# A change to a kernel

A Trainium2 kernel in Tile. Each change is traced through the code before it is run; then its result is given, and at the end why.

## The inputs

From the reference program:

~~~python
D_MODEL = 1024
BATCH = 1
SEQ = 2048
DEPTH = 1
CHUNK = 64
N_LEFT_CHUNKS = 8
BAND = (N_LEFT_CHUNKS + 1) * CHUNK
A_HEADS = 8
A_HEAD_DIM = 64
A_WIDTH = A_HEADS * A_HEAD_DIM
REL_CLIP = 256
B_HEADS = 8
B_HEAD_DIM = 64
B_WIDTH = B_HEADS * B_HEAD_DIM
IDX_HEADS = 8
IDX_DIM = 32
TOPK_MAX = 256
Q_BLOCK = 128
ROPE_THETA = 500000.0
ROT_DIM_B = B_HEAD_DIM // 4
ROT_DIM_IDX = IDX_DIM // 4
EPS = 1e-6
NEG = -1e30
SPLIT_SIZES = (
    A_WIDTH, A_WIDTH, A_WIDTH, A_WIDTH,
    B_WIDTH, B_HEAD_DIM, B_HEAD_DIM, B_WIDTH,
    IDX_HEADS * IDX_DIM, IDX_DIM, IDX_HEADS,
    D_MODEL, D_MODEL,
)
IN_WIDTH = sum(SPLIT_SIZES)
kernel_name = "hybrid_chunked_relpos_dsa_gated_block"
_drawn_inputs = setup_inputs
def setup_inputs(seed: int = 0) -> dict:
    key = jax.random.key(seed)
    ks = jax.random.split(key, 10)
    nrm = jax.random.normal
    return {
        "x": nrm(ks[0], (BATCH, SEQ, D_MODEL), jnp.float32),
        "norm_gain": 1.0 + 0.05 * nrm(ks[1], (DEPTH, D_MODEL), jnp.float32),
        "w_in": nrm(ks[2], (DEPTH, D_MODEL, IN_WIDTH), jnp.float32) * D_MODEL ** -0.5,
        "b_merge": 0.05 * nrm(ks[3], (DEPTH, 2, D_MODEL), jnp.float32),
        "rel_bias": 0.2 * nrm(ks[4], (DEPTH, A_HEADS, 2 * REL_CLIP + 1), jnp.float32),
        "w_branch_a": nrm(ks[5], (DEPTH, A_WIDTH, D_MODEL), jnp.float32) * A_WIDTH ** -0.5,
        "w_branch_b": nrm(ks[6], (DEPTH, B_WIDTH, D_MODEL), jnp.float32) * B_WIDTH ** -0.5,
        "w_out": nrm(ks[7], (DEPTH, D_MODEL, D_MODEL), jnp.float32) * D_MODEL ** -0.5,
        "final_norm_gain": 1.0 + 0.05 * nrm(ks[8], (D_MODEL,), jnp.float32),
    }
def setup_inputs(seed=0):
    import zlib
    import numpy as np
    out = dict(_drawn_inputs(seed))
    spreads = {}
    factors = {'norm_gain': 5.638, 'b_merge': 8.0, 'rel_bias': 8.0}
    for name, (base, spread) in spreads.items():
        noise = np.random.default_rng([zlib.crc32(name.encode()), seed]).standard_normal(out[name].shape)
        drawn = base * np.exp(spread * noise) if base else spread * noise
        out[name] = __import__('jax').numpy.asarray(drawn.astype(out[name].dtype))
    for name, factor in factors.items():
        out[name] = (out[name] * factor).astype(out[name].dtype)
    return out
~~~

## The kernel

This version passes the check below. Parts that the changes do not touch are left out, as marked.

~~~python
from contextlib import ExitStack
import concourse.bass as bass
import concourse.tile as tile
from concourse import mybir
from concourse._compat import with_exitstack
from concourse.masks import make_identity
F32 = mybir.dt.float32
F32R = mybir.dt.float32r
BF16 = mybir.dt.bfloat16
I32 = mybir.dt.int32
I16 = mybir.dt.int16
U16 = mybir.dt.uint16
I8 = mybir.dt.int8
AF = mybir.ActivationFunctionType
OP = mybir.AluOpType
PSUM = bass.MemoryType.PSUM
DRAM = bass.MemoryType.DRAM
S = 2048
D = 1024
KT = D // 128
NT = S // 128
NG = S // 512
H = 8
HD = 64
TOPK = 256
WT = 288
EPS = 1e-6
FAR = 1e30
LGC = 1.0
YB = {"a": 1, "b": 1}
EVERY, MODE = 3, 1
PFB = 1
EARLY = 400
KVO = 6
ROUNDS = 2
OPEN = 142
SGB, TYB = 1, 1
ACC3 = 99
BLOCKS = [2, 4, 5, 6, 7, 8, 9, 10, 11, 12, 13, 14, 15, 3]
PUMP = 4300
SQD = (2,)
FIRST = (2, 4)
SB, HB = 2, 3
WK, WAT = 5, 1
SPL, LEAD = 96, 8
CA_, CB_, TAILB = 26, 9, 260
NEWTON, HALVES = 3, 2
GATE, OFF = 1, 60.0
BI0 = 10
PH, AOF, ASP, BSP = 2, 1, 2, 4
WE = False
QUADS = "qb zb zb qb zb zb ka za za za za ka gb gb qa ga ga qa"
QB, CTB, WSB = 1, 2, 5
W2AT = (2, 0)
TPE, LOE = "gpsimd", "vector"
FMAX = 3.4028234663852886e38
OUT = -2e38
SLOTS = [2048, 1696, 1792, 1920]
PASSES = 8
FADE = 0.8
WIDE = 0.8
SEL0, TOL = 252.0, 4.0
UNITS = [(n, c) for n, k in (("zb", 4), ("za", 4), ("gb", 2), ("ga", 2), ("qb", 2), ("va", 2), ("ka", 2), ("qa", 2))
         for c in range(k)]
def quantile(p):
    from statistics import NormalDist
    return NormalDist().inv_cdf(p)
def tail(z):
    from statistics import NormalDist
    return 1.0 - NormalDist().cdf(z)
def f32(ap):
    return ap.bitcast(F32)
def pieces(n):
    w = [512] * (n // 512) + ([n % 512] if n % 512 else [])
    if len(w) > 1 and w[-1] < 256:
        w[-2:] = [w[-2] + w[-1] - 256, 256]
    return [(sum(w[:i]), w[i]) for i in range(len(w))]
@with_exitstack
def block_kernel(ctx: ExitStack, tc: tile.TileContext, io, dbg=None):
    nc = tc.nc
    x, out = io["x"], io["out"]
    def pool(name, **kw):
        if kw.get("space") != DRAM:
            kw["reuse_waits"] = "tile"
        return tc.tile_pool(name=name, bufs=kw.pop("bufs", 1), **kw)
    consts = ctx.enter_context(pool("consts"))
    dram = ctx.enter_context(pool("dram", space=DRAM))
    def scratch(name, shape, dt=F32):
        if dbg is not None and name in dbg:
            return nc.dram_tensor("dbg_" + name, shape, dt, kind="ExternalOutput").ap()
        return dram.tile(shape, dt, name=name)
# ... lines 92 to 103 left out
    sAD = [scratch(f"sAD{g}", [D, 512]) for g in range(NG)]
    sBD = [scratch(f"sBD{g}", [D, 512]) for g in range(NG)]
    biasD = [scratch(f"biasD{h}", [128, 640]) for h in range(H)]
    tD = scratch("tD", [NG, 128, KT, 512])
    mD = scratch("mD", [NG, 128, KT, 512])
    qD = [scratch(f"qD{u}", [3, 128, 512]) for u in range(len(UNITS))]
    ident = consts.tile([128, 128], F32, name="ident")
    make_identity(nc, ident)
    def rsqrt(pool_, v, tag, n=1):
        y = pool_.tile([128, n], I32, name=tag + "y", tag=tag + "y")
        a = pool_.tile([128, n], F32, name=tag + "a", tag=tag + "a")
# ... lines 115 to 127 left out
    xpool = phase_p.enter_context(pool("xT"))
    ev = phase_p.enter_context(pool("ev", bufs=2))
    a_st = phase_p.enter_context(ExitStack())
    apool = a_st.enter_context(pool("xA"))
    parts = {(s, h, z): (apool if s + h == 2 else xpool).tile([128, 4, 512], F32R, name=f"x{z}{s}{h}")
             for s in range(2) for h in range(2) for z in "hl"}
    class Rows:
        def __init__(self, s, z):
            self.halves = [parts[s, h, z] for h in range(2)]
        def __getitem__(self, i):
            return self.halves[i[1] // 4][(i[0], i[1] % 4) + tuple(i[2:])]
    xh, xl = ([Rows(s, z) for s in range(2)] for z in "hl")
    w_st = phase_p.enter_context(ExitStack())
    wpool = w_st.enter_context(pool("w", bufs=2))
    search_st = ExitStack()
    xpoolr = search_st.enter_context(pool("xTr", side="right"))
    bm = xpoolr.tile([128, 16], F32, name="bm")
    iw = xpoolr.tile([128, NT, H], F32, name="iw")
    ikT = xpoolr.tile([128, S], F32R, name="ikT")
    gcol = xpoolr.tile([128, KT], F32, name="gcol")
    roots = {g: xpoolr.tile([128, 512], F32, name=f"roots{g}") for g in (2, 3)}
    tk = search_st.enter_context(pool("tk", side="right"))
    psp = phase_p.enter_context(pool("psp", space=PSUM))
    SLOT = {0: 0, 1: 1, 2: 0, 3: 1}
    count_ = {}
    def rot(key, n):
        count_[key] = count_.get(key, -1) + 1
        return count_[key] % n
    wcur = {}
    stage = [(wpool, 2, 2)]
    def prep(u, gate=None, at=None):
        if (at or u) in wcur:
            return
        wt = wpool.tile([128, 2, KT, WT], F32R, name="wt", tag="wt")
        if UNITS[u][0] == "va":
            st = stage[-1][0].tile([128, KT, 32], F32, name="wst", tag="wst", bufs=stage[-1][2])
            nc.sync.dma_start(st, io["wV"][UNITS[u][1]])
            nc.scalar.activation(wt[:, 0, :, 256:288], st, AF.Copy)
            nc.gpsimd.tensor_tensor(wt[:, 1, :, 256:288], st, f32(wt[:, 0, :, 256:288]), op=OP.subtract)
        for c in range(2):
            pl, n, bufs = stage[-1]
            for k in range(0, KT, n):
                st = pl.tile([128, n, 128], F32, name="wst", tag="wst", bufs=bufs)
                if gate is not None:
                    nc.gpsimd.tensor_copy(st[:, 0, 0:1], gate)
                nc.sync.dma_start(st, io["wP"][u, c, :, k:k + n, :])
                hi = wt[:, 0, k:k + n, c * 128:(c + 1) * 128]
                nc.scalar.activation(hi, st, AF.Copy)
                nc.gpsimd.tensor_tensor(wt[:, 1, k:k + n, c * 128:(c + 1) * 128], st, f32(hi), op=OP.subtract)
        wcur[at or u] = wt
    def mm3(acc, pairs, first=True, last=True):
        n = len(pairs) * 3
        i = 0
        for (ah, al), (bh, bl) in pairs:
            for a, b in ((ah, bh), (ah, bl), (al, bh)):
                nc.tensor.matmul(acc, a, b, start=(first and i == 0), stop=(last and i == n - 1),
                                 **({} if first and last else {"skip_group_check": True}))
                i += 1
    ones = xpoolr.tile([128, 1], F32, name="ones")
    nc.gpsimd.memset(ones, 1.0)
    psl = search_st.enter_context(pool("psl", space=PSUM, side="right"))
    def split_x(s, k, src, root):
        nc.vector.scalar_tensor_tensor(src, src, gcol[:, k:k + 1], root, op0=OP.mult, op1=OP.mult)
        nc.scalar.activation(xh[s][:, k], src, AF.Copy)
        nc.vector.tensor_tensor(xl[s][:, k], src, f32(xh[s][:, k]), op=OP.subtract)
    with ExitStack() as ph:
        xp = ph.enter_context(pool("xp"))
        ps = ph.enter_context(pool("psx", space=PSUM))
        order = [2, 3, 0, 1]
        all_ = slice(0, 512)
        halves = (slice(0, 256), slice(256, 512))
        xw = wpool.tile([128, 2, KT, WT], F32R, name="xw", tag="wt")
        x32 = [f32(xw).rearrange("p a k n -> p (a k n)")[:, :KT * 512].rearrange("p (k n) -> p k n", k=KT),
               xp.tile([128, KT, 512], F32, name="x32")]
        w01 = wpool.tile([128, 2, KT, WT], F32R, name="w01", tag="wt")
        w2 = xp.tile([128, 2, KT, 128], F32R, name="w2")
        work = tk.tile([128, 4, 512], F32, name="work", tag="sc0")
        more = tk.tile([128, 3, 512], F32, name="more", tag="sc1")
# ... lines 206 to 208 left out
        ss = xp.tile([128, 16], F32, name="ss")
        def w_of(m):
            return (w2[:, 0], w2[:, 1]) if m == 2 else (w01[:, 0, :, m * 128:m * 128 + 128],
                                                        w01[:, 1, :, m * 128:m * 128 + 128])
        def load_x(i, k0, k1, c=all_):
            nc.sync.dma_start(x32[i % 2][:, k0:k1, c], io["xT"][order[i]][:, k0:k1, c])
        def load_w(m, k):
            st = xp.tile([128, 2, 128], F32, name="wis", tag="wis", bufs=6)
            nc.sync.dma_start(st, io["wI"][m][:, k:k + 2, :])
            hi, lo = (w[:, k:k + 2] for w in w_of(m))
            nc.scalar.activation(hi, st, AF.Copy)
            (nc.gpsimd if m else nc.vector).tensor_tensor(lo, st, f32(hi), op=OP.subtract)
        def split_u(i, c=all_):
            s, src = SLOT[order[i]], x32[i % 2]
            for k in range(KT):
                nc.scalar.activation(xh[s][:, k, c], src[:, k, c], AF.Copy, scale=gcol[:, k:k + 1])
                nc.vector.scalar_tensor_tensor(xl[s][:, k, c], src[:, k, c], gcol[:, k:k + 1], f32(xh[s][:, k, c]),
                                               op0=OP.mult, op1=OP.subtract)
        rows_ = {}
        def load_rows(i):
            for j in range(4):
                n = rot("rows", 9)
                t = 4 * order[i] + j
                pl, tag, bufs = ((tk, "gt", 2), (tk, "iqT", 2), (xp, "xr", 2), (xp, "e", 3))[min(n // 2, 3)]
                rows_[i, j] = pl.tile([128, D], F32, name="xrow", tag=tag, bufs=bufs)
                nc.sync.dma_start(rows_[i, j], x[t * 128:(t + 1) * 128, :])
        def squares(i):
            for j in range(4):
                xr = rows_.pop((i, j))
                if j % 2 and i in SQD:
                    nc.vector.tensor_tensor_reduce(xr, xr, xr, 1.0, 0.0, OP.mult, OP.add, accum_out=ss[:, 4 * i + j:4 * i + j + 1])
                else:
                    nc.scalar.activation(xr, xr, AF.Square, accum_out=ss[:, 4 * i + j:4 * i + j + 1])
        inv_ = {}
        def root_columns(i, n):
            v = xp.tile([128, 4 * n], F32, name="v4", tag=f"v{n}{i}")
            nc.vector.tensor_scalar(v, ss[:, 4 * i:4 * i + 4 * n], 1.0 / D, EPS, op0=OP.mult, op1=OP.add)
            r = rsqrt(xp, v, f"rs{n}{i}", 4 * n)
            for z in range(n):
                inv_[i + z] = r[:, 4 * z:4 * z + 4]
        def root_rows(i):
            tr = psl.tile([128, 512], F32, name="trr", tag="lg1")
            for j in range(4):
                nc.tensor.transpose(tr[:, j * 128:j * 128 + 128], inv_[i][:, j:j + 1].to_broadcast([128, 128]), ident)
            nc.scalar.activation(roots_[order[i]], tr, AF.Copy)
        accs, aa = {}, {}
        def chain(i, m, c=all_):
            s_ = SLOT[order[i]]
            if (i, m) not in accs:
                n = rot("first", 7)
                accs[i, m] = (psp, psp, ps, ps, ps, psl, psl)[n].tile([128, 512], F32, name="xa",
                                                                       tag=f"acc{n}" if n < 5 else ("lg0", "ptr0")[n - 5])
            w_ = w_of(m)
            mm3(accs[i, m][:, c], [((w_[0][:, k], w_[1][:, k]), (xh[s_][:, k, c], xl[s_][:, k, c])) for k in range(KT)])
        def evac_i(i, m):
            g = order[i]
            cols = slice(g * 512, g * 512 + 512)
            R, acc = roots_[g], accs.pop((i, m))
            src = acc
            if m == 0:
                cs = xp.tile([128, 2, 512], F32, name="cs", tag="cs")
                nc.sync.dma_start(cs, io["csI"][:, :, cols])
                if i < 2:
                    nc.gpsimd.tensor_tensor(cs, cs, R[:, None, :].to_broadcast([128, 2, 512]), op=OP.mult)
                src = aa[i] = ev.tile([128, 512], F32, name="ea", tag="ef")
                nc.vector.tensor_tensor(src, acc, cs[:, 0], op=OP.mult)
                nc.vector.tensor_tensor(rt[64:128], acc[0:64], cs[0:64, 1], op=OP.mult)
                nc.vector.tensor_tensor(rt[0:64], acc[64:128], cs[64:128, 1], op=OP.mult)
                nc.vector.tensor_tensor(src, src, rt, op=OP.add)
            elif i < 2:
                src = more[:, m]
                nc.vector.tensor_tensor(src, acc, R, op=OP.mult)
            e = xp.tile([128, 2, 512], F32R, name="e", tag="e", bufs=3)
            nc.scalar.activation(e[:, 0], src, AF.Copy)
            nc.vector.tensor_tensor(e[:, 1], src, f32(e[:, 0]), op=OP.subtract)
            q, kb, ik = (t.rearrange("z r n -> r z n")[:, :, cols] for t in (iqD, kB, ikD))
            for dst, r0, r1 in (((ik[0:24], 40, 64), (ik[24:32], 104, 112), (q[0:32], 0, 32), (q[192:224], 64, 96),
                                 (kb[0:8], 32, 40), (kb[8:16], 96, 104)),
                                ((q[32:160], 0, 128),),
                                ((q[160:192], 0, 32), (q[224:256], 32, 64), (kb[16:64], 64, 112)))[m]:
                nc.sync.dma_start(dst, f32(e[r0:r1]))
            if m == 0 and i % 2:
                half = slice(1024, 2048) if i == 1 else slice(0, 1024)
                for a in range(4):
                    nc.sync.dma_start(f32(ikT[32 * a:32 * a + 32, half]), ikD[a // 2][:, half])
        def weights_t(i):
            g = order[i]
            tr = psl.tile([128, 4, 128], F32, name="trw", tag="lg1")
            for j in range(4):
                nc.tensor.transpose(tr[:, j], aa[i][:, j * 128:j * 128 + 128], ident)
            nc.scalar.activation(iw[:, 4 * g:4 * g + 4, :], tr[:, :, 112:120], AF.Copy, scale=0.0625)
        nc.sync.dma_start(gcol, io["g1"])
        for k in range(0, KT, 2):
            load_x(0, k, k + 2, halves[0])
# ... lines 303 to 307 left out
        def load_all(i):
            for k in range(0, KT, 2):
                load_x(i, k, k + 2)
        def scaled(i):
            for k in range(KT):
                split_x(SLOT[order[i]], k, x32[i % 2][:, k], roots_[order[i]])
        def roots_of(i):
            root_columns(i, 1)
            root_rows(i)
        load_all(1)
        load_rows(2)
# ... lines 319 to 322 left out
        for h_ in halves:
            for m in range(3):
                chain(0, m, h_)
        split_u(1)
        squares(2)
        roots_of(2)
        load_rows(3)
        load_all(3)
        load_rows(1)
        squares(0)
        roots_of(0)
        for m in range(3):
            chain(1, m)
        scaled(2)
        for m in range(3):
            evac_i(0, m)
        weights_t(0)
        for m in range(3):
            chain(2, m)
        squares(3)
        roots_of(3)
        squares(1)
        roots_of(1)
        scaled(3)
        prep(0)
        for m in range(3):
            evac_i(1, m)
        weights_t(1)
        for m in range(3):
            evac_i(2, m)
        for m in range(3):
            chain(3, m)
        weights_t(2)
        for m in range(3):
            evac_i(3, m)
        weights_t(3)
    ph = phase_p
    evl = search_st.enter_context(pool("evl", bufs=2, side="right"))
    stage.append((evl, 4, WSB))
    tkl = search_st.enter_context(pool("tkl", side="right"))
    psz = ph.enter_context(pool("psz", space=PSUM))
    psy = search_st.enter_context(pool("psy", space=PSUM))
    pairs = [BLOCKS[i:i + 2] for i in range(0, len(BLOCKS), 2)]
    seed = xpoolr.tile([128, len(pairs), 6, 2], F32, name="seed")
    nc.gpsimd.memset(seed, 0.0)
    inv = xpoolr.tile([128, len(pairs), 2], F32, name="inv")
# ... lines 369 to 377 left out
    steps8 = xpoolr.tile([128, 8], F32, name="steps8")
    for i in range(8):
        nc.gpsimd.memset(steps8[:, i:i + 1], i + 0.5 - TOL)
    over = xpoolr.tile([128, NT], F32, name="over")
    nc.gpsimd.memset(over, 0.0)
    k7 = xpoolr.tile([128, 1], I16, name="k7")
# ... lines 384 to 386 left out
    def load_iq(b):
        iqs[b] = tk.tile([128, H, 128], F32R, name="iqT", tag="iqT", bufs=2)
        for a in range(4):
            nc.sync.dma_start(f32(iqs[b][a * 32:a * 32 + 32]),
                              iqD[a % 2].rearrange("(d h) n -> d h n", h=H)[:, :, b * 128:b * 128 + 128])
    load_iq(BLOCKS[0])
    def logits():
        for b in BLOCKS:
            n = 128 * (b + 1)
            while len(open_) >= 4:
                yield None
            open_.add(b)
            iqT = iqs.pop(b)
            if b != BLOCKS[-1]:
                load_iq(BLOCKS[BLOCKS.index(b) + 1])
            sn = rot("sc", 4)
            sc = (tk, tk, tkl, tkl)[sn].tile([128, SLOTS[sn]], F32, name="sc", tag=f"sc{sn}")
            for hf in range(2):
                for c0, w in pieces(n):
                    o_ = sc[:, c0:c0 + w]
                    for h in range(hf * 4, hf * 4 + 4):
                        ln = rot("lg", 5)
                        lg = (psl, psl, psl, psy, psy)[ln].tile([128, 512], F32, name="lg", tag=("lg0", "lg1", "ptr0", "lg2", "ptr1")[ln])
                        nc.tensor.matmul(lg[:, :w], iqT[:, h, :], ikT[:, c0:c0 + w], start=True, stop=True)
                        lg = lg[:, :w]
                        nc.scalar.activation(lg, lg, AF.Relu)
                        wv = iw[:, b, h:h + 1]
                        if h == 0:
                            nc.vector.tensor_scalar(o_, lg, wv, 0.0, op0=OP.mult, op1=OP.add)
                        else:
                            nc.vector.scalar_tensor_tensor(o_, lg, wv, o_, op0=OP.mult, op1=OP.add)
                        yield 120 + w * 1.11
            nc.vector.memset(sc[0:64, n - 64:n], OUT)
            nc.sync.dma_start(scD[b, :, :n], sc[:, :n])
            scores[b] = sc[:, :n]
            ready.append(b)
    def count(src, thr, op, o, acc):
        nc.vector.tensor_scalar(o, src, thr, 0.0, op0=op, op1=OP.add, accum_out=acc)
    def search():
        for p, pr in enumerate(pairs):
# ... lines 427 to 430 left out
            A = n.index(max(n))
            st = tk.tile([128, 6, 2], F32, name="st", tag="st")
            sm = tk.tile([128, 12, 2], F32, name="sm", tag="sm")
            mk = tk.tile([128, 2, 2], I32, name="msk", tag="msk")
# ... lines 435 to 437 left out
            for k in range(2):
                for j, f_ in enumerate((AF.Copy, AF.Square)):
                    jk = tk.tile([128, S], BF16, name="jk", tag="gt", bufs=2)
# ... lines 441 to 458 left out
            for i in range(PASSES - 1):
                jk = tk.tile([128, S], I8, name="jk8", tag="jk8")[:, :n[A]]
                nc.scalar.activation(jk, sc[A], AF.Sign, bias=st[:, 0, A:A + 1], scale=-1.0, accum_out=sgn[:, A:A + 1])
                D = 1 - A
                jk = tk.tile([128, S], BF16, name="jk", tag="gt", bufs=2)[:, :n[D]]
# ... lines 464 to 480 left out
            for k, b in enumerate(pr):
                jk = tk.tile([128, S], BF16, name="jk", tag="gt", bufs=2)[:, :n[k]]
# ... lines 483 to 487 left out
                v8 = tk.tile([128, 2, 8], F32, name="v8", tag="v8")
# ... lines 489 to 494 left out
                far = tk.tile([128, S], BF16, name="far", tag="gt", bufs=2)[:, :n[k]]
# ... lines 496 to 499 left out
    def search_again():
        bad = tk.tile([128, NT + 1], F32, name="bad", tag="bad")
# ... lines 502 to 504 left out
        total = psl.tile([128, 512], F32, name="lg", tag="lg0")[0:1, 0:1]
        nc.tensor.matmul(total, bad[:, NT:NT + 1], ones, start=True, stop=True)
        flag = xpoolr.tile([128, 1], I32, name="flag")
# ... lines 508 to 514 left out
    def bits_of(b):
        n = 128 * (b + 1)
        sc = tk.tile([128, SLOTS[0]], F32, name="sc", tag="sc0")[:, :n]
        nc.gpsimd.dma_start(sc, scD[b, :, :n])
        sm = tk.tile([128, 8], F32, name="smb", tag="smb")
        cnt, T, t1, tb, cand, need = (sm[:, j:j + 1] for j in range(6))
        half = sc.bitcast(I16).rearrange("p (n t) -> p n t", t=2)
        hi, lo, eq = (q.tile([128, S], I16, name="i16" + t, tag=t)[:, :n]
                      for q, t in ((tk, "sc1"), (tkl, "sc2"), (tkl, "sc3")))
        junk = tk.tile([128, S], I16, name="junk16", tag="gt", bufs=2)[:, :n]
# ... lines 525 to 528 left out
        for part, src, first, want in ((0, hi, 0.0, float(TOPK)), (1, lou, 32768.0, need)):
            nc.vector.memset(cand, first)
            for i in reversed(range(16)):
                count(src, cand, OP.is_ge, junk, cnt)
                nc.vector.tensor_scalar(tb, cnt, want, -float(1 << i), op0=OP.is_lt, op1=OP.mult)
                nc.vector.scalar_tensor_tensor(cand, tb, float((1 << i) // 2), cand, op0=OP.add, op1=OP.add)
            if part == 0:
                s16, t16 = (tk.tile([128, 2], I16, name=q, tag=q) for q in ("s16", "t16"))
                v16 = tk.tile([128, 2], I16, name="v16", tag="v16")
# ... lines 538 to 546 left out
        gt = tk.tile([128, S], BF16, name="gt", tag="gt", bufs=2)[:, :n]
        cs = tk.tile([128, S], I16, name="cs", tag="gt", bufs=2)[:, :n]
# ... lines 549 to 551 left out
        nc.vector.tensor_tensor_scan(cs, eq, eq, 0.0, op0=OP.add, op1=OP.bypass)
        nc.vector.scalar_tensor_tensor(eq, cs, t1, eq, op0=OP.is_le, op1=OP.mult)
# ... lines 554 to 556 left out
    nc.sync.dma_start(bm, io["bm"])
# ... lines 558 to 560 left out
    def pump(budget):
        owed[0] += budget
        stuck = set()
        while threads and owed[0] > 0 and len(stuck) < len(threads):
# ... lines 565 to 567 left out
            except StopIteration:
                del threads[t]
                continue
            if cost is None:
                stuck.add(t)
                continue
            stuck.clear()
            owed[0] -= cost
# ... lines 576 to 580 left out
    def bias_half(j, gate):
        h, half = j // 2, j % 2
        c_ = slice(half * 320, half * 320 + 320)
        bt = ev.tile([128, 320], F32, name="bt", tag="ef")
        nc.gpsimd.tensor_copy(bt[:, 0:1], gate)
        nc.sync.dma_start(bt, io["bias"][h][:, c_])
        nc.gpsimd.tensor_scalar(bt, bt, -1.0, None, op0=OP.mult)
        if half:
            nc.gpsimd.memset(bt[0:64, 256:320], FAR)
        else:
            nc.gpsimd.memset(bt[64:128, 0:64], FAR)
        nc.sync.dma_start(biasD[h][:, c_], bt)
    def hl_tile(tag):
        if early_:
            return ev.tile([128, 512], F32R, name=tag + "t", tag="ef")
        return evl.tile([128, 512], F32R, name=tag, tag=tag)
    early_ = []
    def evac(kind, ct, g, acc, own=None):
        cols = slice(g * 512, (g + 1) * 512)
        rows = slice(ct * 128, ct * 128 + 128)
        if kind in ("ga", "gb"):
            e = f32(own) if own is not None else ev.tile([128, 512], F32, name="ef", tag="ef")
# ... lines 603 to 605 left out
        if kind in ("za", "zb"):
            j = ct + (8 if kind == "zb" else 0)
            e = f32(own) if own is not None else ev.tile([128, 512], F32, name="ef", tag="ef")
            nc.scalar.activation(e, acc, AF.Sigmoid, bias=bm[:, j:j + 1])
            nc.sync.dma_start((sAD if kind == "za" else sBD)[g][rows], e)
            return
        dst = {"qa": qA, "ka": kA, "qb": qB}[kind][g]
        scl = 1.0 if kind == "ka" else -0.125
        src = acc
        if kind == "qb" and ct == 0:
            tb = evl.tile([128, 2, 512], F32, name="cst", tag="cst", bufs=1)
            nc.sync.dma_start(tb, io["csQ"][:, :, cols])
            a = f32(own) if own is not None else ev.tile([128, 512], F32, name="ra", tag="ef")
            bt = ev.tile([128, 512], F32, name="rb", tag="ef")
# ... lines 620 to 631 left out
    def evac_v(c, g, o, acc):
        vv = ev.tile([128, 2, 32], F32R, name="vvt", tag="ef") if early_ else evl.tile([128, 2, 32], F32R, name="vv", tag="vv")
        nc.scalar.activation(vv[:, 0], acc[:, 256:288], AF.Copy)
        nc.vector.tensor_tensor(vv[:, 1], acc[:, 256:288], f32(vv[:, 0]), op=OP.subtract)
        nc.sync.dma_start(vB[:, 4 * g + o, :].rearrange("p (l c d) -> p c l d", l=2, c=2)[:, c], f32(vv))
        acc = acc[:, 0:256]
        e = hl_tile("eh").rearrange("p (h l d) -> p h l d", h=4, l=2)
        v = acc.rearrange("p (h d) -> p h d", h=4)
        nc.scalar.activation(e[:, :, 0, :], v, AF.Copy)
        nc.vector.tensor_tensor(e[:, :, 1, :], v, f32(e[:, :, 0, :]), op=OP.subtract)
        nc.sync.dma_start(vA[g][o * 128:(o + 1) * 128, c * 4:c * 4 + 4], f32(e))
    nu = len(UNITS)
    a_, b_ = nu - 2, nu - 1
    of = {k: [u for u in range(nu) if UNITS[u][0] == k] for k in dict(UNITS)}
# ... lines 646 to 657 left out
    after = {}
# ... lines 659 to 677 left out
    def open_late():
# ... lines 679 to 686 left out
        kBt = att.tile([128, 2, S], F32R, name="kBt")
        vBt = att.tile([128, NT, 128], F32R, name="vBt")
        mk01 = att.tile([128, 2, 256], BF16, name="mk01")
# ... lines 690 to 692 left out
    def y_of(m, G):
        if (m, G) not in ys:
            ys[m, G] = [(dna if m == "a" else dn).tile([128, 4, 512], F32R, name=f"y{m}{i}", tag=f"y{m}{i}", bufs=1)
                        for i in range(2)]
        return ys[m, G]
    def next_p():
        i = rot("P", 3 if late else 2)
        return (wp_, wp_, wp2)[i].tile([128, 4096], F32, name="P", tag=f"P{i}")
    def next_pt(shape):
        i = rot("pt", 3 if late else 2)
        return (pe, pe, pl_ps)[i].tile(shape, F32, name="pt", tag=f"pt{i}")
    def next_o(shape):
        i = rot("O", 2 if late else 1)
        return (pe, pl_ps)[i].tile(shape, F32, name="O", tag=f"O{i}")
    def next_s():
        i = rot("s", 2)
        return pe.tile([128, 512], F32, name="s", tag=f"s{i}")
    def softmax_piece(ps_, add, first, dst, mx):
        nc.vector.tensor_tensor_reduce(dst, ps_, add, 1.0, FMAX if first else mx, OP.add, OP.min, accum_out=mx)
    turn = [PH]
    def split(hi, lo, src, n):
        turn[0] += 1
        if MODE == 3:
            c = n * SPL // 128
            nc.scalar.activation(hi, src, AF.Copy)
            pf = wk.tile([128, 512], F32, name="pf", tag="pf", bufs=PFB)[:, :n - c]
# ... lines 719 to 721 left out
        elif EVERY and turn[0] % EVERY == 0:
            pf = wk.tile([128, 512], F32, name="pf", tag="pf", bufs=PFB)[:, :n]
# ... lines 724 to 733 left out
    def load_a(G, h):
        base = max(0, 4 * G - 4)
        q = ld.tile([128, 2, 512], F32R, name="qs", tag="qs")
# ... lines 737 to 739 left out
        kk = ld.tile([128, 1024], F32R, name="kk", tag="kk")
        v = ld.tile([128, 8, 128], F32R, name="vs", tag="vs")
# ... lines 742 to 744 left out
        bias = ld.tile([128, 640], F32, name="bias", tag="bias")
        nc.sync.dma_start(bias, biasD[h])
        return base, q, kk, v, bias
    def a_unit(G, h):
        st = {}
        def loads():
            st["ld"] = load_a(G, h)
            if h % 2 == 0:
                sg = ld.tile([128, 512], F32, name="sg", tag="sg", bufs=SGB)
                nc.sync.dma_start(sg, gAD[G][(h // 2) * 128:(h // 2) * 128 + 128])
                shared["sg", "a", h // 2] = sg
        def one():
            base, q, kk, v, bias = st["ld"]
            P = next_p()
            P = P[:, :2560].rearrange("p (j n) -> p j n", j=4)
            st["P"] = P
            mx = shared["mx"] = sml.tile([128, 4], F32, name="mx", tag="mx", bufs=4)
            if h % 2 == 0:
                shared["sum", "a", h // 2] = sml.tile([128, 2, 4], F32, name="sum", tag="sum", bufs=4)
# ... lines 764 to 780 left out
        def two():
            base, q, kk, v, bias = st["ld"]
            P = st["P"]
            O = next_o([128, 512])
# ... lines 785 to 801 left out
            for p_ in packs:
# ... lines 803 to 809 left out
                ph_ = wk.tile([128, 512], F32R, name="pth", tag="pth", bufs=HB)
                pl_ = wk.tile([128, 512], F32R, name="ptl", tag="ptl", bufs=HB)
# ... lines 812 to 822 left out
            ty = wy.tile([128, 512], F32, name="ty", tag="ty", bufs=TYB)
            if h % 2 == 0:
                shared["y"] = wy.tile([128, 512], F32, name="y", tag="y")
# ... lines 826 to 835 left out
    def finish(m, G, pair, y, sm, sg, cols):
        n = 4
        nc.vector.reciprocal(sm, sm)
        rb = wz.tile([128, n, 2, HD], F32, name="rb", tag="rb", bufs=1)
# ... lines 840 to 849 left out
    def b_unit(b, u):
        n = 128 * (b + 1)
        st = {}
        def loads():
            if u == 0:
                q = ldb.tile([128, H, 128], F32R, name="qsB", tag="qsB")
                nc.sync.dma_start(f32(q), qB[b // 4].rearrange("l r h n -> (l r) h n")[:, :, (b % 4) * 128:(b % 4 + 1) * 128])
                sg = ldb.tile([128, 4, 128], F32, name="sgB", tag="sgB")
                nc.sync.dma_start(sg, gBD[b // 4].rearrange("(c p) n -> p c n", p=128)[:, :, (b % 4) * 128:(b % 4 + 1) * 128])
                if b < 2:
                    mk = mk01[:, b, :]
                else:
                    mk = ldb.tile([128, S], BF16, name="mk", tag="mk")
                    nc.sync.dma_start(mk[:, :n], mskD[b, :, :n])
                shared["b", b] = (q, sg, mk)
        def one():
            q, sg, mk = shared["b", b]
            P = next_p().rearrange("p (a n) -> p a n", a=2)
            mx = shared["mx"] = sml.tile([128, 4], F32, name="mx", tag="mx", bufs=4)
            st["P"], st["sum"] = P, shared.setdefault(("sumB", b, u // 2), sml.tile([128, 4], F32, name="sumB", tag="sumB", bufs=3)) if u % 2 == 0 else shared["sumB", b, u // 2]
# ... lines 870 to 879 left out
        def two():
            P = st["P"]
            if u % 2 == 0:
                shared["OB"] = next_o([128, 4, 128])
            O = shared["OB"]
            o_ = O[:, (u % 2) * 2:(u % 2) * 2 + 2, :].rearrange("p a n -> p (a n)")
            for kt in range(0, b + 1, 2):
# ... lines 887 to 891 left out
                ph_ = wk.tile([128, 2, 256], F32R, name="pth", tag="pth", bufs=HB)
                pl_ = wk.tile([128, 2, 256], F32R, name="ptl", tag="ptl", bufs=HB)
# ... lines 894 to 901 left out
            if u % 2 == 1:
                q, sg, mk = shared["b", b]
                ty = wy.tile([128, 2, 128], F32, name="tyb", tag="ty", bufs=TYB)
                y = wy.tile([128, 2, 128], F32, name="yb", tag="y")
# ... lines 906 to 911 left out
                rb = wz.tile([128, 4, HD], F32, name="rbb", tag="rb", bufs=1)
# ... lines 913 to 927 left out
    def branch(m, G, c):
        rows = slice(c * 128, (c + 1) * 128)
        st = dn.tile([128, 4, 128], F32, name="dst", tag="dst", bufs=1)
        nc.sync.dma_start(st, io["wA" if m == "a" else "wB"][c])
        wt = dn.tile([128, 2, 4, 128], F32R, name="dw", tag="dw", bufs=1)
        nc.scalar.activation(wt[:, 0], st, AF.Copy)
        nc.gpsimd.tensor_tensor(wt[:, 1], st, f32(wt[:, 0]), op=OP.subtract)
        sg = dn.tile([128, 512], F32, name="sig", tag="sig")
        nc.sync.dma_start(sg, (sAD if m == "a" else sBD)[G][rows])
        acc = psd.tile([128, 512], F32, name="d", tag="d", bufs=1)
        mm3(acc, [((wt[:, 0, k, :], wt[:, 1, k, :]), (y_of(m, G)[0][:, k, :], y_of(m, G)[1][:, k, :])) for k in range(4)])
        t_ = dn.tile([128, 512], F32, name="dt", tag="dt")
        nc.vector.tensor_tensor(t_, acc, sg, op=OP.mult)
# ... lines 941 to 944 left out
        ta = dn.tile([128, 512], F32, name="ta", tag="ta")
# ... lines 946 to 948 left out
    def drain(g):
        for _ in g:
            pass
# ... lines 952 to 966 left out
    at = {z: i for i, z in enumerate(seq)}
# ... lines 968 to 978 left out
    def load_w(k, pair=None, one_=None, tags=(("dst", 1), ("dst", 1)), e=None):
        hi, lo = pair if pair else (one_[:, 0], one_[:, 1])
        for hf in range(2):
            c_ = slice(hf * 512, hf * 512 + 512)
            st = dn.tile([128, 512], F32, name="ost", tag=tags[hf][0], bufs=tags[hf][1])
            nc.sync.dma_start(st, io["wO"][:, k, c_])
            if e:
                e.tensor_copy(hi[:, c_], st)
            else:
                nc.scalar.activation(hi[:, c_], st, AF.Copy)
            (e or nc.vector).tensor_tensor(lo[:, c_], st, f32(hi[:, c_]), op=OP.subtract)
        ws[k] = hi, lo
# ... lines 991 to 993 left out
    def early(k):
        if k < 3:
            tag = ("qs", "kk", "vs")[k]
            load_w(k, pair=[ld.tile([128, D], F32R, name="wos" + p_, tag=tag) for p_ in "hl"], e=WE and nc.gpsimd)
        else:
            load_w(k, one_=dna.tile([128, 2, D], F32R, name="wosy", tag=f"ya{k - 3}", bufs=1), e=WE and nc.gpsimd)
    mts = {}
    def load_m(t):
        mts[t] = wp_.tile([128, 2, KT, 256], F32R, name="mm", tag=f"P{(t // 2) % 2}")
        g, o = divmod(t, 4)
        for k in range(0, KT, 2):
            mf = dn.tile([128, 2, 256], F32, name="mf", tag="ta")
            nc.sync.dma_start(mf, mD[g, :, k:k + 2, o * 128:o * 128 + 256])
            nc.scalar.activation(mts[t][:, 0, k:k + 2], mf, AF.Copy)
            (nc.vector if t < 2 else nc.gpsimd).tensor_tensor(mts[t][:, 1, k:k + 2], mf, f32(mts[t][:, 0, k:k + 2]), op=OP.subtract)
    def load_kv(g):
        if g and GATE:
            nc.gpsimd.tensor_copy(kBt[:, 0, g * 512:g * 512 + 1], shared["mx"][:, 0:1])
            nc.gpsimd.tensor_copy(vBt[:, 4 * g, 0:1], shared["mx"][:, 0:1])
        for a in range(2):
            nc.sync.dma_start(f32(kBt[a * 64:a * 64 + 64, :, g * 512:g * 512 + 512]),
                              kB.rearrange("l d n -> d l n")[:, :, g * 512:g * 512 + 512])
        nc.sync.dma_start(f32(vBt[:, 4 * g:4 * g + 4, :]), vB[:, 4 * g:4 * g + 4, :])
# ... lines 1017 to 1043 left out
    due, paused = [0.0, 0.0], []
    def tick(x):
        due[1] += x
        if threads:
            pump(PUMP * x)
        elif due[1] > OPEN:
            if not early_:
                open_early()
            due[0] += x * ROUNDS
            while due[0] >= 1 and not paused:
                due[0] -= 1
                if next(att_gen) == "late":
                    paused.append(1)
    again = []
    def norm_again(g):
        def part(k):
            xs = tkl.tile([128, 2, 512], F32, name="xs", tag="xs", bufs=2)
            nc.sync.dma_start(xs, io["xT"][g][:, k:k + 2, :])
            for z in range(2):
                split_x(SLOT[g], k + z, xs[:, z], roots[g])
        return [lambda k=k: part(k) for k in range(0, KT, 2)]
    def next_acc(i):
        n = rot("acc", 3 if 1 < i < ACC3 else 2)
        return (psp, psp, psz)[n].tile([128, 512], F32, name="acc", tag=f"acc{n}")
    def block(s, h):
        return lambda k: (xh[s][:, 4 * h + k], xl[s][:, 4 * h + k])
    A11, A12, A21, A22 = block(0, 0), block(0, 1), block(1, 0), block(1, 1)
    def combine(dst, a, b, op, k):
        (ah, al), (bh, bl), (dh, dl) = a(k), b(k), dst(k)
        t, t2 = (evl.tile([128, 512], F32, name="ct", tag="ct", bufs=CTB) for _ in range(2))
        nc.gpsimd.tensor_tensor(t, f32(ah), f32(bh), op=op)
        nc.vector.tensor_tensor(t2, f32(al), f32(bl), op=op)
        nc.vector.tensor_tensor(t, t, t2, op=OP.add)
        nc.scalar.activation(dh, t, AF.Copy)
        nc.vector.tensor_tensor(dl, t, f32(dh), op=OP.subtract)
    unit_ = []
    def signs(z):
        if not unit_:
            unit_.append(tkl.tile([128, 2, 512], F32R, name="unit", tag="xs", bufs=2)[:, :, 0:128])
            for i in range(2):
                nc.gpsimd.tensor_scalar(unit_[0][:, i], ident, 1.0 - 2.0 * i, None, op0=OP.mult)
        return unit_[0][:, z]
    def combine_pe(dst, a, b, z, k, free):
        n = (count_["acc"] + 1 + (k % 2 if free == 2 else 0)) % 3
        acc = (psp, psp, psz)[n].tile([128, 512], F32, name="cm", tag=f"acc{n}")
        for i, (w, x_) in enumerate(((0, a(k)[0]), (0, a(k)[1]), (z, b(k)[0]), (z, b(k)[1]))):
            nc.tensor.matmul(acc, signs(w), x_, start=(i == 0), stop=(i == 3))
        dh, dl = dst(k)
        nc.scalar.activation(dh, acc, AF.Copy)
        nc.vector.tensor_tensor(dl, acc, f32(dh), op=OP.subtract)
    def blocks_of(wt, n):
        return wt.rearrange("p z k n -> p z (k n)")[:, :, :n * 512].rearrange("p z (b k n) -> p z b k n", b=n, k=4)
    def split_w(W, st, k):
        nc.scalar.activation(W[:, 0, :, k], st, AF.Copy)
        getattr(nc, LOE).tensor_tensor(W[:, 1, :, k], st, f32(W[:, 0, :, k]), op=OP.subtract)
    def prep_one(u, at):
        wt = wpool.tile([128, 2, KT, WT], F32R, name="wt", tag="wt")
        W = blocks_of(wt, 4)
        e = getattr(nc, TPE)
        for k in range(4):
            st = evl.tile([128, 4, 128], F32, name="wst", tag="wst", bufs=stage[-1][2])
            nc.sync.dma_start(st, io["wS"][u, k])
            e.tensor_tensor(st[:, 2], st[:, 3], st[:, 2], op=OP.subtract)
            e.tensor_tensor(st[:, 3], st[:, 2], st[:, 1], op=OP.add)
            e.tensor_tensor(st[:, 3], st[:, 0], st[:, 3], op=OP.subtract)
            split_w(W, st, k)
        wcur[at] = W
    def product(acc, W, b, x_, first, last):
        mm3(acc, [((W[:, 0, b, k], W[:, 1, b, k]), x_(k)) for k in range(4)], first, last)
    def first_half(u, W):
        kind, c2 = UNITS[u]
        a, b = next_acc(5), next_acc(5)
        p1, s, d = (evl.tile([128, 512], F32, name=f"q{z}", tag=f"q{z}", bufs=QB) for z in range(3))
# ... lines 1117 to 1131 left out
    for i, (how, r_, u, g) in enumerate(jobs):
        kind, c2 = UNITS[u]
        wt, s_ = wcur[r_], SLOT[g]
        if how == "one":
            for n, _ in enumerate(first_half(u, wt)):
                if u == quads[-1] and n == 1:
                    for k in range(4):
                        combine_pe(A21, A22, A21, 1, k, 1)
                tick(0.5)
        for c in range(0 if how == "one" else 4 if kind == "va" else 2):
            acc = next_acc(i)
            if kind == "va":
                c_ = slice(c * 128, c * 128 + 128)
                mm3(acc[:, :WT], [((xh[s_][:, k, c_], xl[s_][:, k, c_]), (wt[:, 0, k, :], wt[:, 1, k, :]))
                                  for k in range(KT)])
                evac_v(c2, g, c, acc[:, :WT])
                for _ in range(1):
                    if again:
                        again.pop(0)()
                tick(0.5)
            else:
                w_ = slice(c * 128, c * 128 + 128)
                mm3(acc, [((wt[:, 0, k, w_], wt[:, 1, k, w_]), (xh[s_][:, k, :], xl[s_][:, k, :]))
                          for k in range(KT)])
                evac(kind, c2 * 2 + c, g, acc)
                for _ in range(2):
                    if again:
                        again.pop(0)()
                tick(1)
        if i in range(BI0, BI0 + 16):
            bias_half(i - BI0, f32(wt[:, 1, KT - 1, 255:256]))
# ... lines 1163 to 1166 left out
        for n in after.get(i, []):
            if n < nu:
                prep(n)
            elif n < 2 * nu:
                prep(n - nu, at=n)
            else:
                while again:
# ... lines 1174 to 1177 left out
    def prep_two(q):
        u = quads[q]
        wt = w2.tile([128, 2, 3, 4, 128], F32R, name="wt2", tag="wt2", bufs=3)
        W = [wt[:, :, z] for z in range(3)]
        e = getattr(nc, TPE)
        for k in range(4):
            if (q, k) < W2AT:
                st = evl.tile([128, 4, 128], F32, name="wst", tag="wst", bufs=stage[-1][2])[:, 0:3]
            else:
                st = w2.tile([128, 3, 128], F32, name="wst2", tag="wst2", bufs=4)
            nc.sync.dma_start(st, io["wS"][u, k, :, 1:4])
            e.tensor_tensor(st[:, 1], st[:, 1], st[:, 0], op=OP.subtract)
            e.tensor_tensor(st[:, 0], st[:, 2], st[:, 1], op=OP.subtract)
            split_w(wt, st, k)
        second.setdefault(q, [None, None, None])[0] = W
    def load_sums(q):
        second.setdefault(q, [None, None, None])[1] = [w2.tile([128, 512], F32R, name="part", tag=f"p{z}", bufs=2) for z in range(3)]
        for z in range(3):
            nc.sync.dma_start(f32(second[q][1][z]), qD[quads[q]][(2, 1, 0)[z]])
    def part(q, z):
        u = quads[q]
        kind, c2 = UNITS[u]
        W, sums, acc = second[q]
        if z == 0:
            acc = second[q][2] = next_acc(5)
        mm3(acc, [((W[z][:, 0, k], W[z][:, 1, k]), (A21, A11, A12)[z](k)) for k in range(4)], z == 0, z == 2)
        s = sums[z]
        nc.vector.tensor_tensor(f32(s), acc, f32(s), op=OP.add)
        evac(kind, c2 * 2 + (z > 0), 2 if z == 2 else 3, f32(s), own=s)
        tick(0.5)
# ... lines 1208 to 1241 left out
    with ExitStack() as ph:
        wo = ph.enter_context(pool("wo"))
        hp = ph.enter_context(pool("hp", bufs=2))
        for k in range(WK, KT):
            load_w(k, one_=wo.tile([128, 2, D], F32R, name=f"wos{k}"),
                   tags=((("sig", 2), ("sig", 2)), (("dt", 2), ("dt", 2)), (("dst", 1), ("dst", 1)))[(KT - 1 - k) % 3])
        g2 = wo.tile([128, D], F32, name="g2")
        nc.sync.dma_start(g2, bass.AP(tensor=io["g2"].tensor, offset=io["g2"].offset, ap=[[0, 128], [1, D]]))
        xrs, accs = {}, {}
        def load_r(t):
            xrs[t] = hp.tile([128, D], F32, name="xr", tag="xr")
            nc.sync.dma_start(xrs[t], x[t * 128:(t + 1) * 128, :])
        def product(t, hf, k0, k1):
            m, o = mts[t - t % 2], t % 2 * 128
            if k0 == 0:
                n = (2 * t + hf) % 4
                accs[t, hf] = pe.tile([128, 512], F32, name="po", tag=("s0", "s1", "pt0", "pt1")[n])
            n_ = slice(hf * 512, hf * 512 + 512)
            i = 0
            for k in range(k0, k1):
                mh, ml = (m[:, z, k, o:o + 128] for z in range(2))
                for a, b in ((mh, ws[k][0]), (mh, ws[k][1]), (ml, ws[k][0])):
                    nc.tensor.matmul(accs[t, hf], a, b[:, n_], start=(k == 0 and i == 0), stop=(k == KT - 1 and i == 2))
                    i = (i + 1) % 3
# ... lines 1266 to 1270 left out
        for t in range(NT):
# ... lines 1272 to 1278 left out
            hh = hp.tile([128, D], F32, name="hh", tag="hh")
            ss = hp.tile([128, 2], F32, name="ss2", tag="ss2")
# ... lines 1281 to 1285 left out
            v = hp.tile([128, 1], F32, name="vr", tag="vr")
# ... lines 1287 to 1330 left out
    def table(half):
        inv = (500000.0 ** (-np.arange(half, dtype=f) / f(half)).astype(np.float64)).astype(f)
        ang = np.arange(S, dtype=f)[:, None] * inv[None]
        return np.cos(ang).astype(f), np.sin(ang).astype(f)
# ... lines 1335 to 1342 left out
def program(arrays, dbg=None):
    import concourse.bacc as bacc
    nc = bacc.Bacc("TRN2", target_bir_lowering=False, num_devices=1)
    io = {n: nc.dram_tensor(n, a.shape, mybir.dt.from_np(a.dtype), kind="ExternalInput").ap() for n, a in arrays.items()}
    io["out"] = nc.dram_tensor("out", (S, D), F32, kind="ExternalOutput").ap()
    with tile.TileContext(nc, schedule_with_timeline_sim=True) as tc:
        block_kernel(tc, io, dbg)
    return nc
def kernel(**inputs):
    from concourse.bass_utils import run_bass_kernel_spmd
    arrays = layouts(inputs)
    nc = program(arrays)
    r = run_bass_kernel_spmd(nc, [arrays], core_ids=[0])
    return r.results[0]["out"].reshape(1, S, D)
~~~

## The check

Each version is built for the chip and then run in the instruction-level simulator with its race detector on. The run must end, and the outputs must be finite and agree with the reference within bounds. A version can fail by a data race, a semaphore race, a deadlock, NaN or inf, wrong values, a read of memory that it has not written, or a refusal by the build. The simulator fills memory that was never written with NaN and refuses most reads of bytes that still belong to an earlier tile. Tile gives a tile its slot at its first write; tiles of one tag take their slots in the order in which the code first writes them, while other ready work may be reordered; a deadlock over slots is found when the kernel is built.

## Change 1, to the kernel above

~~~diff
--- before.py
+++ after.py
@@ -155,7 +155,7 @@
         return count_[key] % n
     wcur = {}
     stage = [(wpool, 2, 2)]
-    def prep(u, gate=None, at=None):
+    def prep(u, gate=None, at=None, via=None):
         if (at or u) in wcur:
             return
         wt = wpool.tile([128, 2, KT, WT], F32R, name="wt", tag="wt")
@@ -165,9 +165,9 @@
             nc.scalar.activation(wt[:, 0, :, 256:288], st, AF.Copy)
             nc.gpsimd.tensor_tensor(wt[:, 1, :, 256:288], st, f32(wt[:, 0, :, 256:288]), op=OP.subtract)
         for c in range(2):
-            pl, n, bufs = stage[-1]
+            pl, n, bufs = via or stage[-1]
             for k in range(0, KT, n):
-                st = pl.tile([128, n, 128], F32, name="wst", tag="wst", bufs=bufs)
+                st = pl.tile([128, n, 128], F32, name="wst", tag="wis" if via else "wst", bufs=bufs)
                 if gate is not None:
                     nc.gpsimd.tensor_copy(st[:, 0, 0:1], gate)
                 nc.sync.dma_start(st, io["wP"][u, c, :, k:k + n, :])
@@ -298,6 +298,7 @@
                 nc.tensor.transpose(tr[:, j], aa[i][:, j * 128:j * 128 + 128], ident)
             nc.scalar.activation(iw[:, 4 * g:4 * g + 4, :], tr[:, :, 112:120], AF.Copy, scale=0.0625)
         nc.sync.dma_start(gcol, io["g1"])
+        nc.sync.dma_start(bm, io["bm"])
         for k in range(0, KT, 2):
             load_x(0, k, k + 2, halves[0])
             load_w(0, k)
@@ -334,21 +335,32 @@
         for m in range(3):
             chain(1, m)
         scaled(2)
+        prep(0, via=(xp, 2, 6))
         for m in range(3):
             evac_i(0, m)
         weights_t(0)
-        for m in range(3):
-            chain(2, m)
         squares(3)
-        roots_of(3)
+        root_columns(3, 1)
+        chain(2, 1)
+        chain(2, 0)
+        root_rows(3)
+        chain(2, 2)
+        evac_i(2, 1)
+        scaled(3)
+        for c in range(2):
+            acc = (ps, psl)[c].tile([128, 512], F32, name="xa", tag=("acc2", "ptr0")[c])
+            c_ = slice(c * 128, c * 128 + 128)
+            mm3(acc, [((wcur[0][:, 0, k, c_], wcur[0][:, 1, k, c_]), (xh[0][:, k], xl[0][:, k])) for k in range(KT)])
+            e = ev.tile([128, 512], F32, name="ef", tag="ef")
+            nc.scalar.activation(e, acc, AF.Sigmoid, bias=bm[:, 8 + c:9 + c])
+            nc.sync.dma_start(sBD[0][c_], e)
+        rot("first", 7)
         squares(1)
         roots_of(1)
-        scaled(3)
-        prep(0)
         for m in range(3):
             evac_i(1, m)
         weights_t(1)
-        for m in range(3):
+        for m in (0, 2):
             evac_i(2, m)
         for m in range(3):
             chain(3, m)
@@ -554,7 +566,6 @@
         nc.vector.tensor_tensor(gt, gt, eq, op=OP.add)
         nc.vector.tensor_scalar(gt, gt, -1.0, -FAR, op0=OP.add, op1=OP.mult)
         nc.gpsimd.dma_start(mskD[b, :, :n], gt)
-    nc.sync.dma_start(bm, io["bm"])
     threads = {0: logits(), 1: search()}
     clock = {0: 0.0, 1: 0.0}
     owed = [0.0]
@@ -1139,6 +1150,9 @@
                         combine_pe(A21, A22, A21, 1, k, 1)
                 tick(0.5)
         for c in range(0 if how == "one" else 4 if kind == "va" else 2):
+            if i == 0:
+                tick(1)
+                continue
             acc = next_acc(i)
             if kind == "va":
                 c_ = slice(c * 128, c * 128 + 128)
~~~

### Trace

1. Hunks in order.
- `prep` gains `via`. When set it replaces `stage[-1]` and stages through tag "wis".
- `bm` is loaded at the start of the phase; the later load goes.
- `prep(0, via=(xp, 2, 6))` moves to just after `scaled(2)`.
- `roots_of(3)` is split. `chain(2, m)` runs in order 1, 0, 2, `evac_i(2, 1)` moves up, and `scaled(3)` moves before `squares(1)`.
- Two new products use `wcur[0]` and `xh[0]`, banks acc2 and ptr0, tag "ef", and `sBD[0]`. An extra `rot("first", 7)` follows.
- The `c` loop of job `i == 0` of the main loop only ticks.

2. Staging. `via=(xp, 2, 6)` gives `n=2`, so the tile is [128,2,128] F32, the shape `load_w` gives tag "wis", also with `bufs=6`. The two `c` passes with k=0,2,4,6 make eight tiles; the seventh needs the first to be free. Each is read by one Copy and one GpSimd subtract, both of the same trip, and nothing later keeps it. `UNITS[0]` is "zb", so the "va" arm, which would still take `stage[-1]`, is not entered. The GpSimd operands are all SBUF.

3. Does `prep(0)` take over memory still in use? Tag "wt" has two slots: `xw`, then `w01`, then this `wt`. `w01` is needed until `chain(3, ·)`, so `wt` must get the slot of `xw`. `xw` is `x32[0]`, used for i=0 and i=2. Its last printed reader is `split_x` inside `scaled(2)`, directly before the call; `load_all(3)` goes to `x32[1]`. The release therefore depends on nothing that comes after `prep(0)`. Every read column 0..255 is written in both planes: c=0 writes 0..127, c=1 writes 128..255, over k=0..7.

4. PSUM rotation. `chain(0)` takes n=0,1,2, `chain(1)` takes 3,4,5. Then (2,1) takes n=6, ptr0; (2,0) takes n=0, acc0; (2,2) takes n=1, acc1. acc0 and acc1 were drained by `evac_i(0, 0)` and `evac_i(0, 1)`, written earlier. The new product c=0 takes acc2, last held by (0,2), which `evac_i(0, 2)` drained. Product c=1 takes ptr0, held by (2,1). Could that wait for ever? `evac_i(2, 1)` is written before it and reads that accumulator, which is why m=1 was pulled ahead.

5. The extra `rot` moves the count from 8 to 9, so n=2 is skipped and `chain(3)` takes n=3,4,5: acc3, acc4, lg0. All three are held by `chain(1)` and drained by `evac_i(1, m)`, which precedes `chain(3)`. No new tag or bank appears; the eight are acc0..acc4, lg0, lg1, ptr0.

6. Tag lg1 has one buffer; from `weights_t(0)` to `weights_t(1)`, in printed order: trw of `weights_t(0)`, trr of `root_rows(3)`, trr of `root_rows(1)`, trw of `weights_t(1)`. Each is evacuated by a ScalarE Copy in the same call. `root_rows(3)` reads `inv_[3]`, set by `root_columns(3, 1)` before it, and `scaled(3)` reads `roots_[1]` after it. These are closed by code order.

7. Does `scaled(3)` spoil the products? `order[3]` is 1 and `SLOT[1]` is 1, so it writes `xh[1]`, `xl[1]` from `x32[1]`. `chain(1, ·)`, the readers of slot 1, is earlier. The products read slot 0, written by `scaled(2)` for group 0. No later line of this phase rewrites slot 0. Each index is a tuple `[:, k]`, which `Rows.__getitem__` accepts.

8. Tag "e" has three slots, shared with row tiles. Could `evac_i(2, 1)`, now ahead of `squares(1)`, wait on a row that only `squares(1)` frees? Even if so, `squares(1)` is a ScalarE Square over loaded rows that does not read anything from `evac_i(2, 1)` or the products, and other ready work may be reordered. Its rows' loads were written much earlier. A delay can result, no cycle.

9. Tag "ef", two buffers: `aa[0]`, the two new `e`, then `aa[1]`, `aa[2]`, `aa[3]`. `aa[0]` ends in `weights_t(0)`, before the new tiles. The new ones end with their stores, which wait for nothing later. Thus `aa[1]` gets a slot. In `evac_i`, moving m=1 of i=2 writes only `q[32:160]` at columns of group 0; the `ikT` reload at i=3 needs `evac_i(2, 0)` and `evac_i(3, 0)`, both still ahead of it.

10. `bm` is [128,16] in `xpoolr`, loaded before any read. The Sigmoid takes `bm[:, 8 + c:9 + c]`, and `evac` for "zb" uses `j = ct + 8`; with c2=0, ct=c. Rows c*128..c*128+127 of `sBD[0]` match too. The PSUM read by ScalarE is legal, and the Trainium skill's page on PSUM allows it; the 512 fp32 output columns fill exactly one 2 KiB bank. In `mm3` the first matmul has `start`, clearing the bits, and each group owns its bank, so the zero-region warning there is met.

11. Is the skipped job the same work? `jobs` is in left-out lines, so its first entry cannot be read. `prep(0)` supplies a `wt` of the two-column form, which fits a plain unit-0 job, and only groups 0 and 1 are in the slots then. If entry 0 were group 1, `sBD[1]` rows 0..255 would never be stored; nothing printed says so. `wcur[0]` stays available to later jobs.

12. Skipping two `next_acc` calls shifts `count_["acc"]` by two. Job 1 starts at acc0 again. From job 2 the modulus is 3: the first index is 2 where it was 4%3=1. `combine_pe` uses `count_["acc"] + 1`, relative to the current count, and `first_half` takes two consecutive slots, so the third stays the one named. By then `count_["acc"]` exists through job 1. The `again` pops skipped at i=0 only matter if the list is filled by then; the two printed consumers and `while again` drain the rest.

13. Pool growth: the wpool "wst" staging is no longer used, and no tag widens. Space closes.

14. No fault follows from the printed lines. The riskiest new access is the product into ptr0 ahead of `evac_i(1, m)`; `evac_i(2, 1)` written before it closes it. The remaining doubt is the unseen first job. The forecast is that the change passes.

Verdict before the run: it passes the check (chance of passing: 86 in 100).

### Result

The version passed the check. It also gave the right result on a Trainium2 chip.

## Why change 1 passed

A near version deadlocked:

~~~text
DeadlockException: Deadlock detected!
Tile cs_950 (needed by I-951, InstDMACopy from kernel.py::270) is waiting for a slot of tag 'cs' (without tag= or offset=, a tile's tag is its name) of pool 'xp' (bufs=1); all of that tag's slots are held by cs_911.
Tile xa_857 (needed by I-858, InstMatmult from kernel.py::183) is waiting for a slot of tag 'acc0' of pool 'psp' (bufs=1); all of that tag's slots are held by xa_745.
Tile xa_972 (needed by I-973, InstMatmult from kernel.py::183) is waiting for a slot of tag 'acc3' of pool 'psx' (bufs=1); all of that tag's slots are held by xa_533.
[cut]
~~~

From that version to this one:

~~~diff
--- before.py
+++ after.py
@@ -349,5 +349,5 @@
         scaled(3)
         for c in range(2):
-            acc = (ps, psp)[c].tile([128, 512], F32, name="xa", tag=("acc2", "acc0")[c])
+            acc = (ps, psl)[c].tile([128, 512], F32, name="xa", tag=("acc2", "ptr0")[c])
             c_ = slice(c * 128, c * 128 + 128)
             mm3(acc, [((wcur[0][:, 0, k, c_], wcur[0][:, 1, k, c_]), (xh[0][:, k], xl[0][:, k])) for k in range(KT)])
~~~

The fragile place is the bank of the second new product. In this version it is `ptr0`, held by `chain(2, 1)`. `evac_i(2, 1)`, written just before, reads that accumulator; with i=2 and m=1 it takes neither a `cs` nor an "ef" tile. So its drain does not wait on the product through either of those tags.

The near version used `acc0`, held by `chain(2, 0)`: likely `xa_745`, with `xa_857` the product waiting for it. Its drain, `evac_i(2, 0)`, is written after the product and needs `cs`, likely `cs_950`. That single slot is held by `cs_911`, likely of `evac_i(1, 0)`.

The code supplies the missing link, which the cut message does not show. Tag "ef" is first written in the order `aa[0]`, the two new `e`, `aa[1]`, `aa[2]`. The second `e` needs the blocked product, so `aa[1]` cannot start, `evac_i(1, 0)` neither frees `cs` nor drains `acc3`, and `chain(3, 0)`, likely `xa_972`, waits too. The cycle closes.

The deciding rule is the stated Tile one: tiles of one tag are first written in code order, and a slot must be released before reuse. The code and the message apply it; no skill page is needed.

The trace in hindsight. The forecast was right. Step 4 decided it: it asked whether the `ptr0` product could wait for ever and closed that with `evac_i(2, 1)`. Step 9 supplied the other half, the order of the "ef" tiles. It did not work out that a bank drained only by `evac_i(2, 0)` would close a cycle.



Steps 11 and 12 rested on the left-out `jobs`: the first entry as the group 0 job of unit 0, and job 1 taking two accumulators. The pass in the simulator and the right result on the chip settle the doubt over the skipped job, and the delay weighed in step 8 formed no cycle.

To carry over. When a new accumulation is put between existing chains and their evacuations, check that the drain of the bank it takes is written before it, and that this drain needs no tile whose tag comes after one of the new work's own tiles.
